# A change to a kernel

A Trainium2 kernel in raw Bass. Each change is traced through the code before it is run; then its result is given, and at the end why.

## The inputs

From the reference program:

~~~python
D_MODEL = 2048
BATCH = 1
SEQ = 256
DEPTH = 2
CHUNK = 64
N_META = 16
ROPE_THETA = 500000.0
NORM_EPS = 1e-5
N_A_LAYERS = DEPTH // 2
N_B_LAYERS = DEPTH - N_A_LAYERS
A_HEADS = 8
A_HEAD_DIM = D_MODEL // (2 * A_HEADS)
A_ROT = A_HEAD_DIM // 4
A_QBLOCK = 128
B_HEAD_DIM = 64
B_Q_HEADS = D_MODEL // B_HEAD_DIM
B_KV_HEADS = 4
B_GROUP = B_Q_HEADS // B_KV_HEADS
B_ROT = B_HEAD_DIM // 4
WINDOW = 128
WINDOW_CHUNKS = WINDOW // CHUNK
DEPTH_2 = 1
Q_BLOCK = 128
SB_HEAD_DIM = 128
SB_WIDTH = D_MODEL // 4
SB_HEADS = SB_WIDTH // SB_HEAD_DIM
FOX_HEAD_DIM = 128
FOX_WIDTH = D_MODEL // 4
FOX_HEADS = FOX_WIDTH // FOX_HEAD_DIM
RWKV_HEAD_DIM = 64
RWKV_WIDTH = D_MODEL // 2
RWKV_HEADS = RWKV_WIDTH // RWKV_HEAD_DIM
DECAY_LORA = 64
AAA_LORA = 64
GATE_LORA = 160
RWKV_IN = 3 * RWKV_WIDTH + DECAY_LORA + AAA_LORA + GATE_LORA
N_BRANCHES = 3
N_IN = 3 * SB_WIDTH + 3 * FOX_WIDTH + FOX_HEADS + RWKV_IN + N_BRANCHES * D_MODEL
D_FF = 4 * D_MODEL
RMS_EPS = 1e-6
def setup_inputs(seed=0):
    out = dict(first_inputs(seed))
    for name, value in second_inputs(seed + 1).items():
        if name != "x":
            out[name + "_2"] = value
    return out
def setup_inputs(seed=0):
    import zlib
    import numpy as np
    out = dict(_drawn_inputs(seed))
    spreads = {}
    factors = {'a_lambda_k2': 3.162,
     'a_subln': 4.431,
     'kv_norm': 8.0,
     'b_norm': 8.0,
     'b_sinks': 8.0,
     'rwkv_k_k_2': 51.884,
     'rwkv_ln_w_2': 2.737,
     'rwkv_ln_b_2': 25.241}
    for name, (base, spread) in spreads.items():
        noise = np.random.default_rng([zlib.crc32(name.encode()), seed]).standard_normal(out[name].shape)
        drawn = base * np.exp(spread * noise) if base else spread * noise
        out[name] = jnp.asarray(drawn.astype(out[name].dtype))
    for name, factor in factors.items():
        out[name] = (out[name] * factor).astype(out[name].dtype)
    return out
~~~

## The kernel

This version passes the check below. Parts that the changes do not touch are left out, as marked.

~~~python
from contextlib import ExitStack
import concourse.bass as bass
import numpy as np
from concourse import mybir
ALU = mybir.AluOpType
ACT = mybir.ActivationFunctionType
F32 = mybir.dt.float32
F32R = mybir.dt.float32r
AX = mybir.AxisListType
D = 2048
SEQ = 256
META = 16
NT = SEQ + META
# ... lines 14 to 36 left out
    at, n = {}, 0
    for name, size in sizes:
        at[name] = (n, n + size)
# ... lines 40 to 46 left out
C_AT, C_N = columns([("ident", 128), ("ones", 128), ("hones", 128), ("tri", 128), ("after", 128),
                     ("not_after", 128), ("future", 128), ("id64", 64), ("strict", 64), ("incl", 64), ("lev1t", 64)]
                    + [(f"lev{b}", 64) for b in LEVELS]
                    + [("reset", 512), ("cos_a", META + NT), ("sin_a", META + NT), ("cos_b", NT), ("sin_b", NT),
                       ("low", 128), ("high", 128), ("neg", 64), ("sel", 4 * 128)])
class Steps:
    def __init__(self, sem, names):
        self.sem, self.per = sem, len(names)
        self.at_ = {n: k + 1 for k, n in enumerate(names)}
        assert len(self.at_) == self.per
        self.now = 0
    def step(self, name):
        self.now += 1
        if self.at_[name] != self.now:
            raise ValueError(f"step {name} out of order, at {self.now}")
        self.now %= self.per
        return 1
    def at(self, name, i=0):
        return self.at_[name] + self.per * i
# ... lines 66 to 77 left out
def build(nc, w, x, params, consts, lora, rows, out, spill):
    with ExitStack() as ctx:
        def sb(name, shape, dtype=F32):
            return ctx.enter_context(nc.sbuf_tensor(name, shape, dtype))
# ... lines 82 to 86 left out
        P = sb("P", [128, P_N])
        xT = sb("xT", [128, KT, NT])
        hh, hl = sb("hh", [128, KT, NT], F32R), sb("hl", [128, KT, NT], F32R)
        og = sb("og", [128, KT, NT])
        st = sb("st", [128, 64])
        eps = sb("eps", [128, 6])
        ARENA = nc.sbuf_bytes_remaining // 4 - 8
# ... lines 94 to 99 stand in the diff
            pass
        PAIR = 2 * KT * SEQ
        ps = ctx.enter_context(nc.psum_tensor("ps", [128, 8, 512], F32))
        def c(name, rows=128):
            a, b = C_AT[name]
            return C[0:rows, a:b]
        def p(name, k=0, rows=128):
            return P[0:rows, P_AT[name][0] + k:P_AT[name][0] + k + 1]
        def carve(sizes):
            got, at = {}, 0
            for name, *shape in sizes:
                n = int(np.prod(shape))
                v = arena[:, at:at + n]
                if len(shape) == 2:
                    v = v.rearrange("p (a b) -> p a b", a=shape[0])
                got[name] = v
                at += n
            if at > ARENA:
                raise ValueError(f"arena: {at} of {ARENA}")
            return got
# ... lines 120 to 125 left out
        def phase(name, **steps):
            return {e: Steps(sem(f"{name}_{e}"), s.split()) for e, s in steps.items()}
# ... lines 128 to 140 left out
        def tile(pe, phase_name, t, i, per, parts, n, m=128, ready=None, late=()):
# ... lines 142 to 144 left out
            for acc, rh, rl, kts in parts:
                for kt in kts:
# ... lines 147 to 153 left out
                    nc.tensor.matmul(acc[0:m, 0:n], wh[:, slot, kt, 0:m], rl[:, kt, 0:n],
                                     start=False, stop=False)
            for acc, rh, rl, kts in parts:
# ... lines 157 to 162 left out
        def token_tile(pe, q, ahead, k, accs, rh, rl, late=()):
            slot = q % 2
            high, low = (x[:, slot, :, :].rearrange("p (k c) n -> p k (c n)", k=4) for x in (wh, wl))
# ... lines 166 to 168 left out
            for j in range(4):
                for b, acc in enumerate(accs):
                    tokens = slice(128 * b, 128 * b + 128)
                    nc.tensor.matmul(acc, rh[:, 4 * k + j, tokens], high[:, j, :], start=(k == 0 and j == 0),
                                     stop=False)
                    nc.tensor.matmul(acc, rl[:, 4 * k + j, tokens], high[:, j, :], start=False, stop=False)
            for j in range(4):
                if j % 2 == 0:
                    pe.wait_ge(lo_done, 2 * q + j // 2 + 1 + 2 * ahead)
                for b, acc in enumerate(accs):
                    tokens = slice(128 * b, 128 * b + 128)
                    ins = nc.tensor.matmul(acc, rh[:, 4 * k + j, tokens], low[:, j, :], start=False,
# ... lines 181 to 183 left out
        def opening(pe, phase_name, acc, rh, rl, n, split, t=0):
            q = FIRST[phase_name] + t
            pe.wait_ge(hi_done, q + 1)
            for kts in (range(12), range(12, KT)):
                for kt in kts:
# ... lines 189 to 191 left out
                    nc.tensor.matmul(acc[:, 0:n], wh[:, q % 2, kt, :], rl[:, kt, 0:n], start=False, stop=False)
# ... lines 193 to 198 left out
        def opening_two(pe, phase_name, accs, rh, rl, n, split):
            for kts in (range(12), range(12, KT)):
                for t, acc in enumerate(accs):
                    q = FIRST[phase_name] + t
                    pe.wait_ge(hi_done, q + 1)
                    for kt in kts:
# ... lines 205 to 207 left out
                        nc.tensor.matmul(acc[:, 0:n], wh[:, q % 2, kt, :], rl[:, kt, 0:n], start=False, stop=False)
# ... lines 209 to 215 left out
        def opening_by_quarter(pe, phase_name, accs, rh, rl, n, split):
            first_ = FIRST[phase_name]
            def high(t, kts):
                for kt in kts:
                    nc.tensor.matmul(accs[t][:, 0:n], wh[:, (first_ + t) % 2, kt, :], rh[:, kt, 0:n], start=(kt == 0),
                                     stop=False)
                    nc.tensor.matmul(accs[t][:, 0:n], wh[:, (first_ + t) % 2, kt, :], rl[:, kt, 0:n], start=False,
                                     stop=False)
            def low(t, kts):
# ... lines 225 to 232 left out
            for k in range(2):
                pe.wait_ge(split.V.sem, split.V.at(f"l{k}"))
                high(0, range(4 * k, 4 * k + 4))
            low(0, range(8))
            pe.wait_ge(hi_done, first_ + 2)
            high(1, range(8))
            pe.wait_ge(split.V.sem, split.V.at("l2"))
            high(0, range(8, 12))
            low(0, range(8, 12))
            high(1, range(8, 12))
            low(1, range(12))
            pe.wait_ge(split.V.sem, split.V.at("l3"))
            high(0, range(12, KT))
            low(0, range(12, KT)).then_inc(tile_done, 1)
            high(1, range(12, KT))
            low(1, range(12, KT)).then_inc(tile_done, 1)
        def part(pe, phase_name, t, k, acc, rh, rl, n):
# ... lines 250 to 253 left out
            if k < 4:
                for kt in range(4 * k, 4 * k + 4):
                    nc.tensor.matmul(acc[:, 0:n], wh[:, slot, kt, :], rh[:, kt, 0:n], start=(kt == 0), stop=False)
                    ins = nc.tensor.matmul(acc[:, 0:n], wh[:, slot, kt, :], rl[:, kt, 0:n], start=False, stop=False)
# ... lines 258 to 265 left out
        def mm(o, lhsT, rhs, start=True, stop=True):
            return nc.tensor.matmul(o, lhsT, rhs, start=start, stop=stop)
# ... lines 268 to 330 left out
        class Factor:
# ... lines 332 to 344 left out
            def dve_col(self, eng):
# ... lines 346 to 355 left out
                eng.wait_ge(self.A.sem, self.A.at("root"))
                nc.vector.reciprocal(self.col, self.col)\
                    .then_inc(V.sem, V.step("col"))
            def act(self, eng):
                eng.wait_ge(self.V.sem, self.V.at("meta"))
                nc.scalar.activation(self.col, self.col, ACT.Sqrt)\
                    .then_inc(self.A.sem, self.A.step("root"))
# ... lines 363 to 368 left out
        class TwoNorms:
# ... lines 370 to 415 left out
            def dve_col(self, eng):
                V = self.V
                eng.wait_ge(self.T.sem, self.T.at("sum"))
                nc.vector.tensor_scalar(self.col[:, 0:2], self.means[:, 0:2], 1e-5, None, ALU.add)\
                    .then_inc(V.sem, V.step("v1"))
                eng.wait_ge(V.sem, V.at("v1"))
# ... lines 422 to 424 left out
                eng.wait_ge(self.A.sem, self.A.at("root"))
                nc.vector.reciprocal(self.col, self.col)\
                    .then_inc(V.sem, V.step("col"))
            def act_root(self, eng):
                eng.wait_ge(self.V.sem, self.V.at("v2"))
                nc.scalar.activation(self.col, self.col, ACT.Sqrt)\
                    .then_inc(self.A.sem, self.A.step("root"))
            def pe_all(self, eng):
                eng.wait_ge(self.V.sem, self.V.at("col"))
                for k in range(4):
                    ins = mm(self.running[:, 128 * k:128 * k + 128], self.col[:, k:k + 1].to_broadcast([128, 128]),
                             c("ident"))
# ... lines 437 to 443 left out
            def dve_pair(self, eng):
# ... lines 445 to 456 left out
                def rest(k):
                    f = slice(4 * k, 4 * k + 4)
                    eng.wait_ge(A.sem, A.at(f"n{k}"))
                    nc.vector.tensor_tensor(hl[:, f, 0:n], self.normed(k), hh[:, f, 0:n].bitcast(F32), ALU.subtract)\
# ... lines 461 to 480 left out
        class Quarters:
            size = 4
            class V:
                pass
# ... lines 485 to 488 left out
        class Product:
            def __init__(self, name, units, rhs, n, dst, add, split, after=None):
                self.split, self.after = split, after
                self.units, self.rhs, self.n, self.dst, self.add = units, rhs, n, dst, add
                self.V = phase(name, v=" ".join(f"t{t}" for t in range(8)))["v"]
            def high(self, eng, t, quarters):
# ... lines 495 to 503 left out
            def low(self, eng, t, quarters):
# ... lines 505 to 514 left out
            def ends_two(self, eng):
                eng.wait_ge(SB["v"].sem, SB["v"].at("gate", STEPS_B - 1))
                self.low(eng, 0, range(3))
                self.high(eng, 1, range(3))
                self.low(eng, 1, range(3))
                for t in range(2):
                    self.high(eng, t, range(3, 4))
                    self.low(eng, t, range(3, 4)).then_inc(tile_done, 1)
# ... lines 523 to 576 left out
                    if t:
                        early.dve(eng, t - 1)
                early.dve(eng, 15)
        SI = phase("start", a="h0 h1 h2 h3 h4 h5 q0 q1 q2 q3",
                   v=f"l0 l1 hi l2 l3 a0 a1 a2 f1 s{KT - 1} rs ck cm sk sm qs ns")
        squares_a = arena[:, ARENA - 16 * NT:ARENA].rearrange("p (k a n) -> p k a n", k=4, a=4)
        class Tokens:
# ... lines 584 to 597 stand in the diff
        ROOT = 40
        BLOCK1, META_Q = 144, 416
        lam_steps = phase("lam", v="prod1 prod2 diff neg", t="sum", a="exp")
        def lam_pe(pe):
            pe.wait_ge(lam_steps["v"].sem, lam_steps["v"].at("prod2"))
            mm(ps[:, 6, 0:2], c("ones"), st[:, LAM + 1:LAM + 3])\
                .then_inc(lam_steps["t"].sem, lam_steps["t"].step("sum"))
        def lam_act(act):
            act.wait_ge(lam_steps["t"].sem, lam_steps["t"].at("sum"))
            nc.scalar.activation(st[:, LAM + 3:LAM + 5], ps[:, 6, 0:2], ACT.Exp)\
                .then_inc(lam_steps["a"].sem, lam_steps["a"].step("exp"))
        def lam_products(dve):
            V = lam_steps["v"]
            for k in range(2):
                nc.vector.tensor_tensor(st[:, LAM + 1 + k:LAM + 2 + k], p("lam", 2 * k), p("lam", 2 * k + 1),
                                               ALU.mult)\
                    .then_inc(V.sem, V.step(f"prod{k + 1}"))
        def lam_dve(dve):
            V = lam_steps["v"]
            dve.wait_ge(lam_steps["a"].sem, lam_steps["a"].at("exp"))
            nc.vector.tensor_tensor(st[:, LAM:LAM + 1], st[:, LAM + 4:LAM + 5], st[:, LAM + 3:LAM + 4],
                                           ALU.subtract)\
                .then_inc(V.sem, V.step("diff"))
            dve.wait_ge(V.sem, V.at("diff"))
            nc.vector.tensor_scalar(st[:, LAM:LAM + 1], st[:, LAM:LAM + 1], -LAMBDA_INIT, None, ALU.add)\
                .then_inc(V.sem, V.step("neg"))
        def start_act(act):
            A = SI["a"]
            act.wait_ge(eps_set, 7)
            nc.scalar.activation(st[:, 63:64], eps[:, 3:4], ACT.Square)
            act.wait_ge(p_in, 16)
            for k in range(3):
                act.wait_ge(x_in[k], 16)
                for kt in range(4 * k, 4 * k + 4):
                    ins = nc.scalar.activation(hh[:, kt, :], xT[:, kt, :], ACT.Copy, scale=p("a", kt))
# ... lines 633 to 642 left out
        def start_dve(dve):
# ... lines 644 to 646 left out
            def rest(k):
                for kt in range(4 * k, 4 * k + 4):
# ... lines 649 to 652 left out
                    ins = nc.vector.scalar_tensor_tensor(out=hl[:, kt, :], in0=xT[:, kt, :], scalar=p("a", kt),
                                                         in1=hh[:, kt, :].bitcast(F32), op0=ALU.mult,
                                                         op1=ALU.subtract)
# ... lines 656 to 664 left out
            for s in range(4):
                h = slice(8 * (s % 2), 8 * (s % 2) + 8)
                dve.wait_ge(hi_done, s // 2 + 1)
                nc.vector.tensor_tensor(wl[:, s // 2, h, :], raw[:, s, :, :], wh[:, s // 2, h, :].bitcast(F32),
                                        ALU.subtract)\
                    .then_inc(lo_done, 1)
            q = squares_a
            for name, ready, o, i_ in (("a0", (A.sem, A.at("q1")), q[:, 0], q[:, 1]),
# ... lines 673 to 681 left out
            nc.vector.tensor_copy(fa["rs"], factor_a.out)\
                .then_inc(V.sem, V.step("rs"))
            cos, sin = (C[:, C_AT[t][0]:C_AT[t][0] + NT] for t in ("cos_a", "sin_a"))
            for name, rows, o, table in (("c", slice(0, 128), fa["cosr"], cos), ("s", slice(0, 32), fa["sinr"], sin)):
                nc.vector.tensor_tensor(o[rows, META:NT], table[rows, META:NT], factor_a.out[rows, 0:SEQ], ALU.mult)\
                    .then_inc(V.sem, V.step(f"{name}k"))
                nc.vector.tensor_tensor(o[rows, 0:META], table[rows, 0:META], factor_a.out[rows, SEQ:NT], ALU.mult)\
                    .then_inc(V.sem, V.step(f"{name}m"))
            dve.wait_ge(factor_a.V.sem, factor_a.V.at("col"))
            nc.vector.tensor_scalar(st[:, A_QS:A_QS + 3], st[:, A_COL:A_COL + 3], SCALE_A, None, ALU.mult)\
                .then_inc(V.sem, V.step("qs"))
            nc.vector.tensor_scalar(st[:, A_NS:A_NS + 6].rearrange("p (a b) -> p a b", b=2),
                                    st[:, A_COL:A_COL + 3].unsqueeze(2).to_broadcast([128, 3, 2]), -SCALE_A, None,
# ... lines 695 to 703 left out
                ins = part(pe, "a", t, k, ps[:, t, :], hh, hl, NT)
                if k == 5:
                    ins.then_inc(tile_done, 1)
        def attn_a_sum(pe, i):
            T, V = SA["t"], SA["v"]
            pe.wait_ge(V.sem, V.at("sqs", i))
            mm(ps[:, 2, 0:NT], c("ones"), fa["sqo"][:, 0, :])\
# ... lines 711 to 717 stand in the diff
            for i in range(HEADS_A):
                for t in range(0 if i else 2, 7):
                    acc = ps[:, t % 2, :]
                    pe.wait_ge(A.sem, A.at(freed[t], i if t >= 2 else i - 1))
                    if i == 0 and t < 4:
                        for piece in range(6):
                            if (t, piece) == (2, 3):
# ... lines 725 to 735 left out
                    else:
                        for piece in range(6):
                            if piece == 3:
                                attn_a_sum(pe, i - 1)
                            ins = part(pe, "a", 8 * i, piece, acc, hh, hl, NT)
                        ins.then_inc(tile_done, 1)
                pe.wait_ge(A.sem, A.at("v1", i))
# ... lines 743 to 751 stand in the diff
                    .then_inc(T.sem, T.step("wt"))
# ... lines 753 to 766 stand in the diff
            attn_a_sum(pe, HEADS_A - 1)
            spin(4, c("ident"), 4)
        def attn_a_scores(pe, i, lower, upper):
            A, T, V = SA["a"], SA["t"], SA["v"]
            k, q = fa["k"], fa["q"]
            pe.wait_ge(V.sem, V.at("qadd", i))
            for a in range(2):
                o = ps[:, 4 + a, :]
                def scores(rows, query, keys, at):
                    return nc.tensor.matmul(o[rows, at + keys.start:at + keys.stop], q[:, a, query], k[:, a, keys],
# ... lines 777 to 781 left out
                ins = scores(slice(0, META), slice(256, NT), slice(0, META), META_Q)
            ins\
                .then_inc(T.sem, T.step("scores"))
            pe.wait_ge(A.sem, A.at("v1", i))
            if i:
                pe.wait_ge(V.sem, V.at("var", i - 1))
            for tok in range(2):
                for d in range(2):
                    nc.tensor.transpose(ps[:, 2, 256 * tok + 128 * d:256 * tok + 128 * d + 128],
                                        fa["vT"][:, d, 128 * tok:128 * tok + 128], c("ident"))
            for d in range(2):
                ins = nc.tensor.transpose(ps[0:META, 3, 128 * d:128 * d + 128], fa["vT"][:, d, 256:NT], c("ident"))
            ins\
                .then_inc(T.sem, T.step("vt"))
        def attn_a_act(act):
            A, T, V = SA["a"], SA["t"], SA["v"]
            for i in range(HEADS_A):
                ends = i == HEADS_A - 1
                for t in range(2):
# ... lines 801 to 803 left out
                    nc.scalar.activation(fa["k"][:, t, 0:META], ps[:, t, 256:NT], ACT.Copy)
                    nc.scalar.activation(fa["k"][:, t, META:NT], ps[:, t, 0:256], ACT.Copy)\
# ... lines 806 to 810 left out
                for t in range(2):
                    act.wait_ge(tile_done, done("a", 8 * i + 2 + t))
                    nc.scalar.activation(fa["q"][:, t, :], ps[:, t, 0:NT], ACT.Copy)\
                        .then_inc(A.sem, A.step(f"q{t}"))
                    round_weights(act, "a", 8 * i + t + 4)
                for d in range(2):
                    act.wait_ge(tile_done, done("a", 8 * i + 4 + d))
                    if i:
                        act.wait_ge(T.sem, T.at("vt", i - 1))
# ... lines 820 to 825 stand in the diff
                def e(n, rows, o, s):
                    nc.scalar.activation(o, s, ACT.Exp, bias=st[0:rows, A_NB + n:A_NB + n + 1],
                                         scale=st[0:rows, A_QS + n // 2:A_QS + n // 2 + 1],
                                         accum_out=st[0:rows, A_RS + n:A_RS + n + 1])\
                        .then_inc(A.sem, A.step(f"e{n}"))
                for a in range(2):
                    e(a, 128, fa["p0"][:, a, :], ps[:, 4 + a, 0:BLOCK1])
                for a in range(2):
                    e(2 + a, 128, fa["p1"][:, a, :], ps[:, 4 + a, BLOCK1:META_Q])
                for a in range(2):
                    e(4 + a, META, fa["pm"][0:META, a, :], ps[0:META, 4 + a, META_Q:META_Q + META])
                act.wait_ge(V.sem, V.at("gm0", i))
                nc.scalar.activation(fa["ga"][:, 0, :], ps[:, 0, 0:NT], ACT.Silu)\
# ... lines 839 to 845 stand in the diff
                    .then_inc(A.sem, A.step("g1"))
                if ends:
                    split_ao.quarter_act(act, V, V.at("og1", 1), 0)
                    act.wait_ge(eps_set, 6)
                    nc.scalar.activation(st[:, ROOT:ROOT + 1], eps[:, 3:4], ACT.Sqrt)
                else:
                    round_weights(act, "a", 8 * i + 9)
                act.wait_ge(T.sem, T.at("pv", i))
                nc.scalar.activation(fa["sqo"], ps[:, 6:8, 0:NT], ACT.Square)\
                    .then_inc(A.sem, A.step("sqo"))
# ... lines 856 to 859 left out
                nc.scalar.activation(fa["rstd"], fa["rstd"], ACT.Sqrt)\
                    .then_inc(A.sem, A.step("root"))
            round_weights(act, "a_out", 1)
            split_ao.quarter_act(act, V, V.at("og1", HEADS_A - 1), 3)
        def attn_a_dve(dve):
            A, T, V = SA["a"], SA["t"], SA["v"]
            swap = [(r + 16) % 32 for r in range(32)]
            p0, p1, pm = fa["p0"], fa["p1"], fa["pm"]
            def turn_k(i):
                x, sh = fa["k"], fa["sh"][0:32, 0:2]
                dve.wait_ge(A.sem, A.at("k1", i))
                nc.vector.stream_shuffle(sh, x[0:32], swap)\
                    .then_inc(V.sem, V.step("kshuf"))
                dve.wait_ge(V.sem, V.at("kshuf", i))
                nc.vector.tensor_tensor(sh, sh, fa["sinr"][0:32].unsqueeze(1).to_broadcast([32, 2, NT]), ALU.mult)\
                    .then_inc(V.sem, V.step("ksin"))
                nc.vector.tensor_tensor(x, x, fa["cosr"].unsqueeze(1).to_broadcast([128, 2, NT]), ALU.mult)\
                    .then_inc(V.sem, V.step("kcos"))
                dve.wait_ge(V.sem, V.at("kcos", i))
                nc.vector.tensor_tensor(x[0:32], x[0:32], sh, ALU.add)\
                    .then_inc(V.sem, V.step("kadd"))
            def turn_q(i):
                x, xc, sh = fa["q"][0:32], fa["xc"][0:32, 2:4], fa["sh"][0:32, 2:4]
                cos, sin = (C[0:32, o + META:o + META + NT].unsqueeze(1).to_broadcast([32, 2, NT])
                            for o in (C_AT["cos_a"][0], C_AT["sin_a"][0]))
                dve.wait_ge(A.sem, A.at("q1", i))
                nc.vector.tensor_tensor(xc, x, cos, ALU.mult)\
                    .then_inc(V.sem, V.step("qcos"))
                nc.vector.stream_shuffle(sh, x, swap)\
                    .then_inc(V.sem, V.step("qshuf"))
                dve.wait_ge(V.sem, V.at("qshuf", i))
                nc.vector.tensor_tensor(sh, sh, sin, ALU.mult)\
                    .then_inc(V.sem, V.step("qsin"))
                dve.wait_ge(V.sem, V.at("qsin", i))
                nc.vector.tensor_tensor(x, xc, sh, ALU.add)\
                    .then_inc(V.sem, V.step("qadd"))
            def gate(i, d):
# ... lines 897 to 902 stand in the diff
                ends = i == HEADS_A - 1
                turn_k(i)
                turn_q(i)
                dve.wait_ge(T.sem, T.at("scores", i))
                dve.wait_ge(SN.sem, SN.at("high"))
                nc.vector.tensor_reduce(st[:, 0:2], ps[:, 4:6, 0:BLOCK1], AX.X, ALU.max)\
                    .then_inc(V.sem, V.step("mx0"))
                nc.vector.tensor_reduce(st[:, 2:4], ps[:, 4:6, BLOCK1:META_Q], AX.X, ALU.max)\
                    .then_inc(V.sem, V.step("mx1"))
                nc.vector.tensor_reduce(st[0:META, 4:6], ps[0:META, 4:6, META_Q:META_Q + META], AX.X, ALU.max)\
                    .then_inc(V.sem, V.step("mxm"))
                dve.wait_ge(V.sem, V.at("mxm", i))
# ... lines 915 to 927 stand in the diff
                dve.wait_ge(V.sem, V.at("rr", i))
                odd = st[:, A_RR:A_RR + 6].rearrange("p (a b) -> p a b", b=2)[:, :, 1]
                nc.vector.tensor_scalar(odd, odd, st[:, LAM:LAM + 1], None, ALU.mult)\
                    .then_inc(V.sem, V.step("rl"))
                dve.wait_ge(V.sem, V.at("rl", i))
                for n, (w_, rows) in enumerate(((p0, 128), (p1, 128), (pm, META))):
                    r = A_RR + 2 * n
                    s = "01m"[n]
                    nc.vector.tensor_scalar(w_[0:rows, 0, :], w_[0:rows, 0, :], st[0:rows, r:r + 1], None, ALU.mult)\
                        .then_inc(V.sem, V.step(f"n{s}"))
                    dve.wait_ge(V.sem, V.at(f"n{s}", i))
                    nc.vector.scalar_tensor_tensor(
                        out=w_[0:rows, 0, :], in0=w_[0:rows, 1, :], scalar=st[0:rows, r + 1:r + 2],
                        in1=w_[0:rows, 0, :], op0=ALU.mult, op1=ALU.add)\
# ... lines 942 to 949 stand in the diff
                dve.wait_ge(A.sem, A.at("sqo", i))
                nc.vector.tensor_tensor(fa["sqo"][:, 0, :], fa["sqo"][:, 0, :], fa["sqo"][:, 1, :], ALU.add)\
                    .then_inc(V.sem, V.step("sqs"))
                dve.wait_ge(T.sem, T.at("osum", i))
                nc.vector.tensor_scalar(fa["rstd"], ps[:, 2, 0:NT], 1.0 / 256, eps[:, 0:1], ALU.mult, ALU.add)\
                    .then_inc(V.sem, V.step("var"))
                if ends:
                    split_ao.quarter_dve(dve, 1)
                dve.wait_ge(A.sem, A.at("root", i))
                nc.vector.reciprocal(fa["rstd"], fa["rstd"])\
# ... lines 960 to 963 left out
                for d in range(2):
                    nc.vector.scalar_tensor_tensor(
                        out=fa["o"][:, d, :], in0=ps[:, 6 + d, 0:NT], scalar=p("subln", d), in1=fa["rstd"],
                        op0=ALU.mult, op1=ALU.mult)\
                        .then_inc(V.sem, V.step(f"o{d}"))
                dve.wait_ge(A.sem, A.at("g1", i))
                for d in range(2):
                    dve.wait_ge(V.sem, V.at(f"o{d}", i))
                    nc.vector.scalar_tensor_tensor(
                        out=og[:, 2 * i + d, :], in0=fa["o"][:, d, :], scalar=1.0 - LAMBDA_INIT,
                        in1=fa["ga"][:, d, :], op0=ALU.mult, op1=ALU.mult)\
# ... lines 975 to 978 left out
        early_kv = Early("early_kv", "kv", (kh, kl), NT, a_out.blocks(),
                         carve([("pair", 2 * KT * NT), ("y", 2, NT), ("sq", 2, NT), ("acc", NT)]))
        factor_b = Factor("factor_b", early_kv, 0, 44)
        YB = phase("gain_b", a="y0 y1 y2 y3")["a"]
        split_b = Split("split_b", og, (hh, hl), SEQ)
        split_bo = Split("split_bo", og, (gh, gl), SEQ)
        SK = phase("kv", a="c0 c1 k10 m10 k11 m11", t="vt",
                   v="rs cosr sinr shuf rsin rcos radd k00 m00 k01 m01 v2 v3 neg0 neg1 neg2 neg3 neg4 ns v table")
        STEPS_B = 4 * GROUPS_B
        SQ = phase("b_q", a="q", v="rcos shuf rsin radd")
        SB = phase("attn_b", a="e0 e1 e2 e3 es wx g", t="sc wt pv",
                   v="ma mb nb sn den rr p0 p1 p2 p3 w2 gate o")
        f2 = carve([("pair", 2 * KT * NT), ("rs", NT), ("cosr", NT), ("sinr", NT), ("kd", 4, NT), ("v2", 5, 256), ("q", 2, 256), ("sh", 256), ("xc", 256),
                    ("p0", 6, 64), ("p1", 10, 64), ("wx", 512), ("w2", 512), ("gb", 2, 256), ("stb", 32), ("ns", 32),
# ... lines 993 to 1010 left out
        def kd_copy(eng_copy, steps, h, e):
            to = f2["kd"][64 * h:64 * h + 64].rearrange("p (a b) n -> p a b n", b=2)[:, :, e, :]
            of = f2["kv"][64 * e:64 * e + 64, 0:2, :]
            eng_copy(to[:, :, META:NT], of[:, :, 0:SEQ]).then_inc(steps.sem, steps.step(f"k{h}{e}"))
            eng_copy(to[:, :, 0:META], of[:, :, SEQ:NT]).then_inc(steps.sem, steps.step(f"m{h}{e}"))
        def kv_act(act):
            A, V = SK["a"], SK["v"]
            def gain(k):
                for kt in range(4 * k, 4 * k + 4):
                    ins = nc.scalar.activation(og[:, kt, 0:SEQ], xT[:, kt, 0:SEQ], ACT.Copy, scale=p("b", kt))
# ... lines 1021 to 1037 left out
        def kv_dve(dve):
            A, V = SK["a"], SK["v"]
            swap = [r ^ 8 if r < 16 else r for r in range(32)]
            x, sh = f2["kv"][:, 0:2, :], f2["ksh"]
# ... lines 1042 to 1054 left out
            nc.vector.stream_shuffle(sh, x, swap)\
                .then_inc(V.sem, V.step("shuf"))
            dve.wait_ge(V.sem, V.at("shuf"))
            nc.vector.tensor_tensor(sh, sh, both(f2["sinr"]), ALU.mult)\
# ... lines 1059 to 1062 left out
            nc.vector.tensor_tensor(x, x, sh, ALU.add)\
# ... lines 1064 to 1074 left out
            for k, (rows, at) in enumerate((((0, 128), (0, 48)), ((0, 128), (192, 240)), ((0, 64), (128, 192)),
                                          ((0, 64), (448, 512)), ((64, 128), (256, 320)))):
                nc.vector.memset(ps[rows[0]:rows[1], 2:4, at[0]:at[1]], NEG)\
                    .then_inc(V.sem, V.step(f"neg{k}"))
        def turn_kv(pe):
            pe.wait_ge(SK["v"].sem, SK["v"].at("v3"))
            kv = f2["kv"]
            for b in range(5):
                keys = slice(64 * b - 64, 64 * b) if b else slice(NT - 64, NT)
                for k in range(2):
                    for a in range(2):
                        at = 256 * (b % 2) + 128 * k
                        ins = mm(ps[64 * a:64 * a + 64, 4 + b // 2, at:at + 128], kv[:, 2 + k, keys], c("ident"))
            ins\
                .then_inc(SK["t"].sem, SK["t"].step("vt"))
        def attn_b_pe(pe):
            A, T, V = SB["a"], SB["t"], SB["v"]
            q, kd, v2, p0, p1 = f2["q"], f2["kd"], f2["v2"], f2["p0"], f2["p1"]
# ... lines 1093 to 1099 left out
            for s in range(STEPS_B):
                g, ends = s // 4, s == STEPS_B - 1
                pe.wait_ge(SQ["v"].sem, SQ["v"].at("radd", s))
                if s:
                    pe.wait_ge(A.sem, A.at("e3", s - 1))
                halves = [(slice(64 * a, 64 * a + 64), 2 + a) for a in range(2)]
                for rows, at, keys, to in ((slice(0, 64), 0, slice(0, 80), 48), (slice(64, 128), 64, slice(0, 144), 48),
# ... lines 1107 to 1194 left out
        def attn_b_dve(dve):
            A, T, V = SB["a"], SB["t"], SB["v"]
            stb, p0, p1 = f2["stb"], f2["p0"], f2["p1"]
# ... lines 1198 to 1207 left out
                nc.vector.tensor_tensor(f2["sh"], f2["sh"], sine, ALU.mult)\
                    .then_inc(Q.sem, Q.step("rsin"))
                dve.wait_ge(Q.sem, Q.at("rsin", s))
                nc.vector.tensor_tensor(x, product, f2["sh"], ALU.add)\
# ... lines 1212 to 1216 left out
            dve.wait_ge(SK["t"].sem, SK["t"].at("vt"))
# ... lines 1218 to 1224 left out
            for s in range(STEPS_B):
# ... lines 1226 to 1236 left out
                nc.vector.scalar_tensor_tensor(out=s4(B_NB), in0=s4(B_MX), scalar=-SCALE_B, in1=neg_sink,
                                               op0=ALU.mult, op1=ALU.min)\
                    .then_inc(V.sem, V.step("nb"))
                dve.wait_ge(V.sem, V.at("nb", s))
# ... lines 1241 to 1246 left out
                nc.vector.reciprocal(stb[:, B_RR:B_RR + 4], stb[:, B_RR:B_RR + 4])\
                    .then_inc(V.sem, V.step("rr"))
                dve.wait_ge(V.sem, V.at("rr", s))
                for k in range(4):
                    w_ = (p0 if k < 2 else p1).rearrange("p (b a) n -> p b a n", a=2)[:, :, k % 2, :]
# ... lines 1252 to 1390 left out
                nc.tensor.transpose(ps[:, h, 0:128], pr[:, h, 0:128], c("ident"))
                nc.tensor.transpose(ps[:, h, 128:256], pr[:, h, 128:256], c("ident"))
                ins = nc.tensor.transpose(ps[:, h, 256:384], pr[:, h, 256:384], c("ident"))
# ... lines 1394 to 1400 left out
        def zz_act(act):
# ... lines 1402 to 1437 left out
            act.wait_ge(T.sem, T.at("v0"))
            nc.scalar.activation(vv[:, 0:4, :], ybank, ACT.Copy)\
                .then_inc(A.sem, A.step("va"))
# ... lines 1441 to 1490 left out
            act.wait_ge(V.sem, V.at("nb"))
# ... lines 1492 to 1499 left out
            act.wait_ge(T.sem, T.at("v1"))
# ... lines 1501 to 1507 left out
        def zz_dve(dve):
# ... lines 1509 to 1567 left out
            nc.vector.tensor_reduce(st[:, F_MX:F_MX + 4], ps[:, 0:4, 0:128], AX.X, ALU.max)\
                .then_inc(V.sem, V.step("mx0"))
            nc.vector.tensor_reduce(st[:, F_MX + 4:F_MX + 8], ps[:, 0:4, 128:384], AX.X, ALU.max)\
                .then_inc(V.sem, V.step("mx1"))
            dve.wait_ge(V.sem, V.at("mx1"))
            nc.vector.tensor_scalar(st[:, F_NB:F_NB + 8], st[:, F_MX:F_MX + 8], -1.0, None, ALU.mult)\
                .then_inc(V.sem, V.step("nb"))
            dve.wait_ge(A.sem, A.at("x7"))
            nc.vector.reciprocal(st[:, F_RR:F_RR + 8], st[:, F_RS:F_RS + 8])\
                .then_inc(V.sem, V.step("rr"))
            dve.wait_ge(V.sem, V.at("rr"))
            for h in H4:
                for k, s_ in enumerate((slice(0, 128), slice(128, 384))):
                    q = 4 * k + h
                    w_ = fz["p"][:, h, s_]
# ... lines 1583 to 1630 left out
        def halves():
# ... lines 1632 to 1706 left out
        def gate_out(act, i, t):
# ... lines 1708 to 1719 left out
            else:
# ... lines 1721 to 1726 left out
                nc.scalar.activation(tmp[z_][:, p_, :], acc, ACT.Copy,
                                     scale=om[:, 2 * i + 2 + p_, "rkv".index(z_):"rkv".index(z_) + 1])\
# ... lines 1729 to 1758 left out
        def rwkv_pe(pe):
# ... lines 1760 to 1785 left out
            for i in range(ROUNDS):
# ... lines 1787 to 1842 left out
                pe.wait_ge(A.sem, A.at("vT", i))
# ... lines 1844 to 1897 left out
        def rwkv_act(act):
# ... lines 1899 to 1920 left out
            for i in range(ROUNDS):
# ... lines 1922 to 1924 left out
                for p_ in range(2):
                    w_ = ps[:, 0, 256 * p_:256 * p_ + 256]
# ... lines 1927 to 1948 left out
                nc.scalar.activation(in_pairs(fr["vT"]), ps[:, 2:4, 0:256], ACT.Copy)\
                    .then_inc(A.sem, A.step("vT"))
# ... lines 1951 to 1981 left out
                nc.scalar.activation(ps[:, 4, :], ps[:, 4, :], ACT.Sqrt, bias=eps[:, 2:3], scale=1.0 / 64)\
                    .then_inc(A.sem, A.step("root"))
# ... lines 1984 to 1990 left out
        def rwkv_dve(dve):
# ... lines 1992 to 2023 left out
            for i in range(ROUNDS):
                dve.wait_ge(A.sem, A.at("w1", i))
# ... lines 2026 to 2104 left out
                dve.wait_ge(A.sem, A.at("vT", i))
# ... lines 2106 to 2153 left out
                dve.wait_ge(A.sem, A.at("root", i))
# ... lines 2155 to 2308 left out
        def mlp_opening(pe):
            A, V = SX["a"], SX["v"]
            first_ = FIRST["mlp"]
            def high(k):
# ... lines 2313 to 2323 left out
            def low(k):
# ... lines 2325 to 2363 left out
        def mix_act(act):
# ... lines 2365 to 2375 left out
                    act.wait_ge(V.sem, V.at("both"))
# ... lines 2377 to 2384 left out
            nc.scalar.activation(fx["col"], fx["col"], ACT.Sqrt)\
                .then_inc(A.sem, A.step("root"))
# ... lines 2387 to 2400 left out
        def mix_dve(dve):
            A, T, V = SX["a"], SX["t"], SX["v"]
            a, b = (P_AT[g][0] for g in ("mix_post", "mlp_pre"))
            nc.vector.tensor_tensor(fx["both"], P[:, a:a + KT], P[:, b:b + KT], ALU.mult)\
                .then_inc(V.sem, V.step("both"))
# ... lines 2406 to 2418 left out
            dve.wait_ge(A.sem, A.at("root"))
# ... lines 2420 to 2480 left out
        def mlp_act(act):
# ... lines 2482 to 2490 left out
            def body(i):
# ... lines 2492 to 2515 left out
                if i == 1:
                    act.wait_ge(SN2["t"].sem, SN2["t"].at("sum"))
                    act.dma_start(row, rows).then_inc(row_in, 16)
# ... lines 2519 to 2526 left out
            nc.scalar.activation(fx["col"], fx["col"], ACT.Sqrt)\
                .then_inc(SO["a"].sem, SO["a"].step("root"))
        def mlp_dve(dve):
# ... lines 2530 to 2620 left out
            dve.wait_ge(O.sem, O.at("root"))
# ... lines 2622 to 2676 left out
        def _(dve):
            for k, value in enumerate((1e-5, 1e-6, 64e-5, 1.0)):
                nc.vector.memset(eps[:, k:k + 1], value).then_inc(eps_set, 1)
            nc.vector.memset(st[:, :], 1.0).then_inc(eps_set, 1)
# ... lines 2681 to 2772 left out
def lay_out(w):
# ... lines 2774 to 2782 left out
    def put_rows(m):
        nonlocal n
        for fb in range(4):
            for k in range(4):
                rows = m[512 * k:512 * k + 512, 512 * fb:512 * fb + 512]
# ... lines 2788 to 2852 left out
    def cols(name, v, k=0):
        v = np.asarray(v).reshape(-1)
        rows = min(128, len(v))
# ... lines 2856 to 2893 left out
~~~

## The check

Each version is built for the chip and then run in the instruction-level simulator with its race detector on. The run must end, and the outputs must be finite and agree with the reference within bounds. A version can fail by a data race, a semaphore race, a deadlock, NaN or inf, wrong values, a read of memory that it has not written, or a refusal by the build. The simulator fills memory that was never written with NaN and refuses most reads of bytes that still belong to an earlier tile. The race detector takes semaphore waits and drains, with what follows from them, as order. Queue order serves between TensorE's matmuls and transposes, except in the row-tile case below; on another engine it does not order a compute instruction's write after an earlier compute instruction's read, whatever the distance. It also counts as data races, when nothing orders them, two engines on one PSUM bank and 32-partition quadrant, reads included; two matmuls from different row tiles of one tiling mode into one bank and quadrant; and two Pool instructions in which different Q7 cores both read or both write the same 16 partitions, the cores being counted from each operand's start partition. A wait on an engine's compute instruction covers its earlier compute instructions. Most reads of SBUF or PSUM bytes last written under another tensor's name are refused, padding included.

## Change 1, to the kernel above

~~~diff
--- before.py
+++ after.py
@@ -94,6 +94,8 @@
         with nc.sbuf_tensor("arena", [128, ARENA], F32) as arena:
             pass
         with nc.sbuf_tensor("kh", [128, KT, NT], F32R) as kh, nc.sbuf_tensor("kl", [128, KT, NT], F32R) as kl:
+            pass
+        with nc.sbuf_tensor("va", [128, 2560 + 2 * NT], F32R) as va:
             pass
         gh, gl = sb("gh", [128, KT, SEQ], F32R), sb("gl", [128, KT, SEQ], F32R)
         with nc.sbuf_tensor("uh", [128, KT, SEQ], F32R) as uh, nc.sbuf_tensor("ul", [128, KT, SEQ], F32R) as ul:
@@ -584,14 +586,17 @@
             V, sum, n = SI["v"], squares_a[:, 0, 0, :], NT
         factor_a = Factor("factor_a", Tokens, 0, 30)
         SA = phase("attn_a",
-                   a="k0 k1 q0 q1 v0 v1 e0 e1 e2 e3 e4 e5 g0 wT g1 sqo root",
+                   a="k0 k1 q0 q1 v0 v1 vh0 vh1 vh2 e0 e1 e2 e3 e4 e5 g0 wT g1 sqo root",
                    t="scores vt wt pv osum",
-                   v="kshuf ksin kcos kadd qcos qshuf qsin qadd mx0 mx1 mxm nb v0 v vm rr rl n0 w0 n1 w1 nm wm gm0 wTm gm1 sqs "
+                   v="kshuf ksin kcos kadd qcos qshuf qsin qadd mx0 mx1 mxm nb v0 v vm rr rl n0 w0 n1 w1 nm wm gm0 wTm wTml wTl gm1 sqs "
                      "var rstd o0 o1 og0 og1")
-        SN = phase("never", v="low high")["v"]
-        fa = carve([("k", 2, NT), ("q", 2, NT), ("sh", 4, NT), ("xc", 4, NT), ("vT", 2, NT), ("v", 3, 256),
-                    ("ga", 2, NT), ("p0", 2, 144), ("p1", 2, NT), ("pm", 2, META), ("wT", 384), ("wTm", NT),
+        SN = phase("never", v="zero0 zero1 low high")["v"]
+        fa = carve([("halves", 2560 + 2 * NT), ("k", 2, NT), ("q", 2, NT), ("sh", 4, NT), ("xc", 4, NT), ("vT", 2, NT),
+                    ("ga", 2, NT), ("p0", 2, 144), ("p1", 2, NT), ("pm", 2, META),
                     ("sqo", 2, NT), ("rstd", NT), ("o", 2, NT), ("rs", NT), ("cosr", NT), ("sinr", NT)])
+        vs = [va[:, 768 * k:768 * k + 768].rearrange("p (a b) -> p a b", a=3) for k in range(2)]
+        wts = [va[:, 1536 + 512 * k:2048 + 512 * k] for k in range(2)]
+        wms = [va[:, 2560 + NT * k:2560 + NT * k + NT] for k in range(2)]
         A_MX, A_NB, A_RS, A_RR = 0, 6, 12, 18
         LAM = 24
         A_COL, A_NS, A_QS = 30, 33, 48
@@ -711,7 +716,7 @@
                 .then_inc(T.sem, T.step("osum"))
         def attn_a_pe(pe):
             A, T, V = SA["a"], SA["t"], SA["v"]
-            k, q, v, p0, p1, pm = fa["k"], fa["q"], fa["v"], fa["p0"], fa["p1"], fa["pm"]
+            p0, p1, pm = fa["p0"], fa["p1"], fa["pm"]
             freed = ("g0", "g1", "k0", "k1", "q0", "q1", "v0", "v1")
             lower, upper = slice(0, 64), slice(64, 128)
             start_pe(pe)
@@ -743,9 +748,9 @@
                 for piece in range(4):
                     part(pe, "a", 8 * i + 7, piece, ps[:, 1, :], hh, hl, NT)
                 pe.wait_ge(V.sem, V.at("wm", i))
-                nc.tensor.transpose(ps[:, 2, 0:128], p0[:, 0, META:144], c("ident"))
-                nc.tensor.transpose(ps[:, 2, 128:256], p1[:, 0, META:144], c("ident"))
-                nc.tensor.transpose(ps[:, 2, 256:384], p1[:, 0, 144:NT], c("ident"))
+                nc.tensor.transpose(ps[:, 2, 0:128], p1[:, 0, 144:NT], c("ident"))
+                nc.tensor.transpose(ps[:, 2, 128:256], p0[:, 0, META:144], c("ident"))
+                nc.tensor.transpose(ps[:, 2, 256:384], p1[:, 0, META:144], c("ident"))
                 nc.tensor.transpose(ps[0:META, 3, 0:128], p0[:, 0, 0:META], c("ident"))
                 nc.tensor.transpose(ps[0:META, 3, 128:256], p1[:, 0, 0:META], c("ident"))
                 nc.tensor.transpose(ps[0:META, 3, 256:NT], pm[0:META, 0, :], c("ident", META)[:, 0:META])\
@@ -753,14 +758,16 @@
                 for piece in (4, 5):
                     ins = part(pe, "a", 8 * i + 7, piece, ps[:, 1, :], hh, hl, NT)
                 ins.then_inc(tile_done, 1)
-                pe.wait_ge(A.sem, A.at("wT", i))
-                pe.wait_ge(V.sem, V.at("wTm", i))
+                pe.wait_ge(V.sem, V.at("wTl", i))
                 for d in range(2):
                     o = ps[:, 6 + d, :]
                     f = slice(128 * d, 128 * d + 128)
-                    mm(o[:, 0:NT], v[0:META, 2, f], fa["wTm"][0:META, :], stop=False)
-                    mm(o[:, 0:256], v[:, 0, f], fa["wT"][:, 0:256], start=False, stop=False)
-                    ins = mm(o[:, 128:256], v[:, 1, f], fa["wT"][:, 256:384], start=False)
+                    for n, (v_, w_) in enumerate(((0, 0), (0, 1), (1, 0))):
+                        mm(o[:, 0:NT], vs[v_][0:META, 2, f], wms[w_][0:META, :], start=(n == 0), stop=False)
+                    for at, tok in ((256, 0), (0, 1)):
+                        for v_, w_ in ((0, 0), (0, 1), (1, 0)):
+                            ins = mm(o[:, 0:256], vs[v_][:, tok, f], wts[w_][:, at:at + 256], start=False,
+                                     stop=(tok == 1 and v_ == 1))
                 ins\
                     .then_inc(T.sem, T.step("pv"))
             spin(4, c("ident"), 4)
@@ -820,6 +827,11 @@
                     nc.scalar.activation(fa["vT"][:, d, :], ps[:, d, 0:NT], ACT.Copy)\
                         .then_inc(A.sem, A.step(f"v{d}"))
                     round_weights(act, "a", 8 * i + d + 6)
+                act.wait_ge(T.sem, T.at("vt", i))
+                for tok, rows in enumerate((128, 128, META)):
+                    src = ps[0:rows, 2 + tok // 2, 256 * (tok % 2):256 * (tok % 2) + 256]
+                    nc.scalar.activation(vs[0][0:rows, tok, :], src, ACT.Copy, scale=st[0:rows, A_COL + tok:A_COL + tok + 1])\
+                        .then_inc(A.sem, A.step(f"vh{tok}"))
                 act.wait_ge(V.sem, V.at("nb", i))
                 if i:
                     act.wait_ge(T.sem, T.at("wt", i - 1))
@@ -839,7 +851,7 @@
                     .then_inc(A.sem, A.step("g0"))
                 round_weights(act, "a", 8 * i + 8)
                 act.wait_ge(T.sem, T.at("wt", i))
-                nc.scalar.activation(fa["wT"], ps[:, 2, 0:384], ACT.Copy)\
+                nc.scalar.activation(wts[0][:, 128:512], ps[:, 2, 0:384], ACT.Copy)\
                     .then_inc(A.sem, A.step("wT"))
                 act.wait_ge(V.sem, V.at("gm1", i))
                 nc.scalar.activation(fa["ga"][:, 1, :], ps[:, 1, 0:NT], ACT.Silu)\
@@ -897,6 +909,9 @@
                 dve.wait_ge(tile_done, done("a", 8 * i + 6 + d))
                 nc.vector.tensor_tensor(ps[:, d, 0:NT], ps[:, d, 0:NT], fa["rs"], ALU.mult)\
                     .then_inc(V.sem, V.step(f"gm{d}"))
+            for k, w_ in enumerate(wts):
+                nc.vector.tensor_scalar(w_[:, 0:128], c("ident"), 0.0, None, ALU.mult)\
+                    .then_inc(SN.sem, SN.step(f"zero{k}"))
             nc.vector.memset(ps[0:64, 4:6, 80:BLOCK1], NEG).then_inc(SN.sem, SN.step("low"))
             nc.vector.memset(ps[0:64, 4:6, BLOCK1 + 208:META_Q], NEG).then_inc(SN.sem, SN.step("high"))
             for i in range(HEADS_A):
@@ -915,13 +930,13 @@
                 nc.vector.tensor_tensor(st[:, A_NB:A_NB + 6], st[:, A_MX:A_MX + 6], st[:, A_NS:A_NS + 6], ALU.mult)\
                     .then_inc(V.sem, V.step("nb"))
                 dve.wait_ge(T.sem, T.at("vt", i))
-                for tok in range(2):
-                    nc.vector.tensor_scalar(fa["v"][:, tok, :], ps[:, 2, 256 * tok:256 * tok + 256],
-                                            st[:, A_COL + tok:A_COL + tok + 1], None, ALU.mult)\
-                        .then_inc(V.sem, V.step(("v0", "v")[tok]))
-                nc.vector.tensor_scalar(fa["v"][0:META, 2, :], ps[0:META, 3, 0:256],
-                                        st[0:META, A_COL + 2:A_COL + 3], None, ALU.mult)\
-                    .then_inc(V.sem, V.step("vm"))
+                for tok, rows in enumerate((128, 128, META)):
+                    src = ps[0:rows, 2 + tok // 2, 256 * (tok % 2):256 * (tok % 2) + 256]
+                    dve.wait_ge(A.sem, A.at(f"vh{tok}", i))
+                    nc.vector.scalar_tensor_tensor(
+                        out=vs[1][0:rows, tok, :], in0=src, scalar=st[0:rows, A_COL + tok:A_COL + tok + 1],
+                        in1=vs[0][0:rows, tok, :].bitcast(F32), op0=ALU.mult, op1=ALU.subtract)\
+                        .then_inc(V.sem, V.step(("v0", "v", "vm")[tok]))
                 dve.wait_ge(A.sem, A.at("e5", i))
                 nc.vector.reciprocal(st[:, A_RR:A_RR + 6], st[:, A_RS:A_RS + 6])\
                     .then_inc(V.sem, V.step("rr"))
@@ -942,8 +957,14 @@
                         .then_inc(V.sem, V.step(f"w{s}"))
                 gate(i, 0)
                 dve.wait_ge(T.sem, T.at("wt", i))
-                nc.vector.tensor_copy(fa["wTm"][0:META, :], ps[0:META, 3, 0:NT])\
+                nc.vector.tensor_copy(wms[0][0:META, :], ps[0:META, 3, 0:NT])\
                     .then_inc(V.sem, V.step("wTm"))
+                dve.wait_ge(V.sem, V.at("wTm", i))
+                nc.vector.tensor_tensor(wms[1][0:META, :], ps[0:META, 3, 0:NT], wms[0][0:META, :].bitcast(F32), ALU.subtract)\
+                    .then_inc(V.sem, V.step("wTml"))
+                dve.wait_ge(A.sem, A.at("wT", i))
+                nc.vector.tensor_tensor(wts[1][:, 128:512], ps[:, 2, 0:384], wts[0][:, 128:512].bitcast(F32), ALU.subtract)\
+                    .then_inc(V.sem, V.step("wTl"))
                 gate(i, 1)
                 if ends:
                     split_ao.quarter_dve(dve, 0)
~~~

### Trace

1. Hunks, in order.
- H1: new SBUF name `va`, F32R, [128, 2560 + 2·272 = 3104], opened and closed at once like `arena`, `kh`, `kl`, so it lies over the same bytes.
- H2: `SA["a"]` gains `vh0 vh1 vh2`; `SA["v"]` gains `wTml wTl`; `SN` gains `zero0 zero1`. `fa` gains a leading `halves` of 3104 and loses `v`, `wT`, `wTm`. Views `vs`, `wts`, `wms` of `va`.
- H3: unused names dropped.
- H4: the three transposes into bank 2 are reordered.
- H5: PV matmuls into banks 6 and 7 become hi/lo triples; the PE waits on `wTl` only.
- H6: ScalarE waits on `vt` and reads banks 2 and 3 into `vs[0]`, scale `st[:, A_COL + tok]`.
- H7: ScalarE's `wT` copy goes to `wts[0][:, 128:512]`.
- H8: VectorE writes zeros to `wts[k][:, 0:128]` before the head loop.
- H9: VectorE writes `vs[1]` from banks 2 and 3 after each `vh{tok}`.
- H10: VectorE writes `wms[0]`, `wms[1]`, `wts[1]`.

2. Layout. `vs` covers 0:768 and 768:1536, `wts` 1536:2048 and 2048:2560, `wms` 2560:2832 and 2832:3104. The views are disjoint and `halves` reserves exactly 3104 floats at the arena's start. Growth of `fa` is 3104 − (768 + 384 + 272) = 1680 floats. The new total is 3104 + 544·2 + 1088·2 + 544·2 + 288 + 544 + 32 + 544 + 272 + 544 + 816 = 10496. `kh` and `kl` together take 2·16·272 = 8704, and `squares_a` takes the last 4352. `ARENA` cannot be formed from the printed lines, so whether `fa` fits, and whether `rs`, `cosr`, `sinr` (9680:10496) reach `squares_a`, stays open.

3. Step order. ScalarE issues `v0 v1`, then `vh0 vh1 vh2`, then `e0`: as listed. VectorE issues `gm0`, `wTm`, `wTml`, `wTl`, `gm1`: as listed. `SN` runs `zero0 zero1 low high`, values 1 to 4, and `SN.at("high")` is now 4. No `ValueError` arises from `step`.

4. Deadlock? ScalarE now waits on `T.at("vt", i)`. The PE reaches `vt` after `qadd` and `A.at("v1", i)`, both issued before the new wait. The place where `attn_a_scores` is called is left out; `freed[6] = "v0"` precedes the new wait as well. VectorE issues `nb` before it waits on `vh0`, and ScalarE waits on `nb` only after `vh2`. VectorE's new wait on `wT` needs `gm0` and `wt`, both earlier. `gm1` comes after `wTl` and is not needed for `wT`. No cycle shows.

5. Values of PV. Bank 2 now holds 0:128 = p1 keys 144:272, 128:256 = p0 keys 16:144, 256:384 = p1 keys 16:144. In `wts` these land at 128:256, 256:384, 384:512. `at = 256, tok = 0` reads 256:512, key block 0 against queries 0:128 and 128:256. `at = 0, tok = 1` reads zeros for queries 0:128 and key block 1 for queries 128:256. This equals the old sum. `start=(n == 0)` falls on the first matmul per bank, which covers 0:272. The products hi·hi, hi·lo, lo·hi are the intended three.

6. First writes. `vs[.][0:16, 2, :]` is written and read on 16 rows only. `wms` likewise. `wts[k][:, 0:128]` is written by H8 on VectorE, ahead of `wTl` on that engine, so the PE's wait on `wTl` covers it. The zeros are `ident`·0; the wait for `C` is left out. All reads of these bytes go under `va`, written under `va`. The PE's wait on `wTl` covers `wTm` and `wTml`, and through VectorE's wait on `wT` also `wts[0]`; `vm` precedes `wTl` and followed `vh2`.

7. PSUM bank 2 in H6 against H9. `src = ps[0:rows, 2 + tok // 2, 256 * (tok % 2): ...]` gives:
- tok 0: bank 2, columns 0:256, partitions 0:128;
- tok 1: bank 2, columns 256:512, partitions 0:128;
- tok 2: bank 3, columns 0:256, partitions 0:16.

ScalarE issues the three copies back to back after one wait on `vt`; they raise the semaphore to 7, 8, 9 for head 0 (20 steps a head, so 27, 28, 29 for head 1 and 147, 148, 149 for head 7). VectorE for tok 0 waits `A.at("vh0", i)` = 7 and reads bank 2, 0:256. Is ScalarE's tok 1 read of bank 2 ordered with it? VectorE has waited only for 7, which covers `vh0` and earlier, not `vh1`. ScalarE has no wait on VectorE between `vh0` and `vh1`; its next such wait is `V.at("nb", i)`, after `vh2`, and it names a step before `v0`. VectorE's earlier waits in the head (`k1`, `q1`, `scores`, `vt`, own steps) all precede `vh1`. So ScalarE's read of bank 2, 256:512 and VectorE's read of bank 2, 0:256 are unordered, on all four quadrants.

8. Do disjoint columns or read-only access excuse it? The Trainium skill, page "PSUM — Partial Sum Buffer", states that any two engines on one bank and quadrant collide, a ScalarE read with a VectorE read included, and whether they touch the same bytes or disjoint columns. The check counts this pair as a data race. The old code had VectorE alone read bank 2 here, so the pair is new, and it is present in head 0.

9. The other tokens. VectorE tok 1 waits on `vh1` and reads bank 2 while ScalarE is on bank 3: different banks. VectorE tok 2 waits on `vh2`, the last ScalarE reader of bank 3. Both close.

10. ScalarE's new scale operand. `st[:, 30:33]` is last written by the reciprocal at `factor_a.V.step("col")`. Which wait brings that to ScalarE before `vh0` of head 0? `vt` follows `qadd`, a VectorE instruction issued after `start_dve`, in which `dve.wait_ge(factor_a.V.sem, factor_a.V.at("col"))` stands. The chain col, qadd, vt, vh0 orders it, given that `start_dve` runs first; the calling lines are left out.

11. H10. VectorE reads bank 3 while ScalarE copies bank 2 for `wT`: different banks. VectorE reads bank 2 only after `A.at("wT", i)`. `wTml` waits on `wTm`, which orders the same-engine read of `wms[0]`. Each instruction has one PSUM input, and inputs start at partition 0.

12. Reuse across heads. The transposes of `wt` overwrite banks 2 and 3 after `wm`, which follows `vm` and hence `vh2`. `attn_a_sum` writes bank 2 after `sqs`, which follows `wTl`. ScalarE rewrites `vs[0]` in head i + 1 after `vt` of that head, a PE instruction later than `pv` of head i, and `vt` waits on `var` of head i, which covers VectorE's reads of `vs[0]`, `wts[0]`. VectorE rewrites `vs[1]`, `wms`, `wts[1]` after `vt` or `wt` of the new head. All ordered.

13. Legality. ScalarE and VectorE write F32R outputs and read them through `.bitcast(F32)`; both matmul operands are F32R; N is 272 or 256, within one bank. H8 uses `tensor_scalar` with an F32R output, and the matmuls with K = 16 rows in F32R are new; the Trainium skill does not say that either is refused. The 16-row and 128-row matmuls into one bank both start at row 0.

14. Weighing. Open and only possible: the arena fit of step 2 and a builder objection in step 13. Certain from the printed waits: step 7, where no semaphore orders ScalarE's `vh1` read and VectorE's `v0` read of bank 2, first met in head 0 once `vt` arrives. The forecast is a data race reported as a PSUM bank conflict on bank 2.

Verdict before the run: it fails with a data race (chance of passing: 4 in 100).

### Result

The version failed with a data race.

~~~text
PsumBankConflict: PSUM bank conflict (core 0): DVE READ(ps) and the earlier Activation READ(ps) both use PSUM bank 2, partitions 0-31, and nothing orders them: the earlier instruction is Activation instruction #37 and engine DVE is only synchronized with Activation instructions through #36.
Prior Instruction I-187 : ACT Activation out=[dt.float32r@va_set+256:[[3104, 128], [1, 256]]] in=[dt.float32@ps_set+1280:[[4096, 128], [1, 256]], 0, dt.float32@st_set+31:[[64, 128], [1, 1]], 0] func=ActivationFunctionType.Copy  update:S[attn_a_a]++1
Current Instruction I-3209 : DVE TensorScalarPtr wait:S[attn_a_a]>=7 out=[dt.float32r@va_set+768:[[3104, 128], [1, 256]]] in=[dt.float32@ps_set+1024:[[4096, 128], [1, 256]], dt.float32@st_set+30:[[64, 128], [1, 1]], dt.float32@va_set:[[3104, 128], [1, 256]]] op0=AluOpType.mult reverse0=False op1=AluOpType.subtract reverse1=False apply_transpose=False is_tensor_scalar_addr=False is_scalar_tensor_tensor=True is_tensor_tensor_scan=False negate_second_output=False  update:S[attn_a_v]++1
~~~

## Trying a fix

Step 7 found this fault. The prior Activation instruction #37 is `vh1`, reading `ps_set+1280`; the current DVE instruction writes `v0` from `ps_set+1024` after `S[attn_a_a]>=7`, which reaches only #36, `vh0`. VectorE must wait for `vh2` before its first read.

~~~diff
--- before.py
+++ after.py
@@ -931,7 +931,7 @@
                     .then_inc(V.sem, V.step("nb"))
                 dve.wait_ge(T.sem, T.at("vt", i))
+                dve.wait_ge(A.sem, A.at("vh2", i))
                 for tok, rows in enumerate((128, 128, META)):
                     src = ps[0:rows, 2 + tok // 2, 256 * (tok % 2):256 * (tok % 2) + 256]
-                    dve.wait_ge(A.sem, A.at(f"vh{tok}", i))
                     nc.vector.scalar_tensor_tensor(
                         out=vs[1][0:rows, tok, :], in0=src, scalar=st[0:rows, A_COL + tok:A_COL + tok + 1],
~~~

At `vh2` all three ScalarE reads of banks 2 and 3 are over, and ScalarE next reads bank 2 for `wT`, after `wt`, which follows `vm`. No step count or space changes. ScalarE needs only `vt` to reach `vh2`, so no cycle of waits arises. What remains is a fault hidden behind this one: the F32R matmuls on 16 rows, or a left-out line that reuses the bytes of `va`. Neither shows in the printed lines, so a pass is likely. Chance of passing: 88 in 100.

The patched version passed the check.

The run confirms that the order closes the conflict; no chip ran the patched version. It cures the fault but adds more order than needed. The text above the patch says "VectorE must wait for `vh2` before its first read", but `vh1` is ScalarE's last read of bank 2 before `wT`, so a wait for it would do for tokens 0 and 1. The patch gives up their overlap with `vh2`'s read of bank 3.

## Why change 1 failed

The deciding rule comes from the Trainium skill, page "PSUM — Partial Sum Buffer": two engines on one bank and quadrant collide, read against read and at disjoint columns included. Before the change VectorE alone read this data out of bank 2.

By the same page a chip would be harmed when the reads overlap: it raises `PSUM_COLLISION`, and colliding readers mostly get wrong data (not run).

The trace in hindsight. The forecast of a data race on bank 2 was right. Step 7 decided it, and step 8 supplied the rule; both hold.

The patched version keeps the same `fa` and the same F32R instructions, so both open doubts, the arena fit of step 2 and a builder objection in step 13, are settled for the build and the simulator. Steps 4, 6 and 10 rested on left-out lines (the call of `attn_a_scores`, the wait for `C`, the order of `start_dve`); the patched version shows no fault there.

To carry over. When a second engine works on PSUM data slice by slice behind the first, map each slice to its bank and quadrant. Each access of one engine to a bank and quadrant must be ordered before or after each access of the other to it, reads included; a wait that covers only the same columns is not enough.
